# A change to a kernel

A Trainium2 kernel in Tile. Each change is traced through the code before it is run; then its result is given, and at the end why.

## The inputs

From the reference program:

~~~python
D_MODEL = 1024
BATCH = 1
SEQ = 1024
DEPTH = 1
DSA_PATTERNS = ((128, 1), (512, 4), (2048, 16))
DSA_GROUPS = 3
DSA_HEADS = 8
DSA_HEAD_DIM = 64
DSA_WIDTH = DSA_HEADS * DSA_HEAD_DIM
DSA_BLOCK = 128
ROPE_THETA = 10000.0
GDN_HEADS = 8
GDN_KEY_DIM = 64
GDN_VAL_DIM = 64
GDN_K_WIDTH = GDN_HEADS * GDN_KEY_DIM
GDN_V_WIDTH = GDN_HEADS * GDN_VAL_DIM
GDN_CONV = 4
GDN_CHUNK = 64
NORM_EPS = 1e-6
IN_SIZES = (
    DSA_GROUPS * 3 * DSA_WIDTH,
    DSA_WIDTH,
    2 * GDN_K_WIDTH + GDN_V_WIDTH,
    GDN_V_WIDTH,
    GDN_HEADS,
    GDN_HEADS,
    D_MODEL,
    D_MODEL,
)
IN_WIDTH = sum(IN_SIZES)
kernel_name = 'hybrid_dilated_attn_gated_deltanet_block'
_drawn_inputs = setup_inputs
def setup_inputs(seed: int = 0) -> dict:
    key = jax.random.key(seed)
    ks = jax.random.split(key, 12)
    f32 = jnp.float32
    x = jax.random.normal(ks[0], (BATCH, SEQ, D_MODEL), f32)
    norm_w = 1.0 + 0.05 * jax.random.normal(ks[1], (DEPTH, D_MODEL), f32)
    w_in = jax.random.normal(ks[2], (DEPTH, D_MODEL, IN_WIDTH), f32) * D_MODEL ** -0.5
    conv_w = jax.random.normal(ks[3], (DEPTH, GDN_CONV, 2 * GDN_K_WIDTH + GDN_V_WIDTH), f32) * GDN_CONV ** -0.5
    a_log = jnp.log(jax.random.uniform(ks[4], (DEPTH, GDN_HEADS), f32, 1.0, 16.0))
    dt_bias = 0.5 * jax.random.normal(ks[5], (DEPTH, GDN_HEADS), f32)
    gdn_norm_w = 1.0 + 0.05 * jax.random.normal(ks[6], (DEPTH, GDN_VAL_DIM), f32)
    w_up_a = jax.random.normal(ks[7], (DEPTH, DSA_WIDTH, D_MODEL), f32) * DSA_WIDTH ** -0.5
    w_up_b = jax.random.normal(ks[8], (DEPTH, GDN_V_WIDTH, D_MODEL), f32) * GDN_V_WIDTH ** -0.5
    w_out = jax.random.normal(ks[9], (DEPTH, D_MODEL, D_MODEL), f32) * D_MODEL ** -0.5
    final_norm_w = 1.0 + 0.05 * jax.random.normal(ks[10], (D_MODEL,), f32)
    return {'x': x, 'norm_w': norm_w, 'w_in': w_in, 'conv_w': conv_w, 'a_log': a_log,
            'dt_bias': dt_bias, 'gdn_norm_w': gdn_norm_w, 'w_up_a': w_up_a, 'w_up_b': w_up_b,
            'w_out': w_out, 'final_norm_w': final_norm_w}
def setup_inputs(seed=0):
    import zlib
    import numpy as np
    out = dict(_drawn_inputs(seed))
    spreads = {}
    factors = {'gdn_norm_w': 3.654}
    for name, (base, spread) in spreads.items():
        noise = np.random.default_rng([zlib.crc32(name.encode()), seed]).standard_normal(out[name].shape)
        drawn = base * np.exp(spread * noise) if base else spread * noise
        out[name] = jnp.asarray(drawn.astype(out[name].dtype))
    for name, factor in factors.items():
        out[name] = (out[name] * factor).astype(out[name].dtype)
    return out
~~~

## The kernel

This version passes the check below. Parts that the changes do not touch are left out, as marked.

~~~python
from contextlib import ExitStack
import numpy as np
import concourse.bass as bass
import concourse.tile as tile
from concourse import mybir
from concourse._compat import with_exitstack
F32 = mybir.dt.float32
F16 = mybir.dt.float16
BF16 = mybir.dt.bfloat16
AF = mybir.ActivationFunctionType
ALU = mybir.AluOpType
AX = mybir.AxisListType
PSUM = bass.MemoryType.PSUM
S = 1024
D = 1024
KT = 8
EPS = 1e-6
H_SCALE = 16.0
W_SCALE = 256.0
P_SCALE = 1.0 / (H_SCALE * W_SCALE)
NEG = -1.0e30
U_ATT = 0
U_GDN = 18
U_Z = 24
U_GATE = 28
N_UNITS = 36
RUNS = 32
SOLVE_LATER = 1500
FETCH = (8, 14)
ATT_LEAD = 6
ATT_PACE = (2, 2, 1)
ATT_PACE_LAST = (2, 1, 1)
V_LAG = 14
K_LAG = 4
Q_LAG = 10
PACE = (3, 2, 3)
OB_LAG = 12
MERGE_LAG = 1
T0 = 2
M_LAG = 12
def att_unit(g, hs, what):
    return U_ATT + (g * 2 + hs) * 3 + what
def gdn_unit(hb, what):
    return U_GDN + hb * 3 + what
@with_exitstack
def hybrid_block(ctx: ExitStack, tc: tile.TileContext, A, dbg=None):
    nc = tc.nc
    V, SC, PE, GP = nc.vector, nc.scalar, nc.tensor, nc.gpsimd
    def dump(name, ap):
        if dbg and name in dbg:
            nc.sync.dma_start(out=dbg[name], in_=ap)
    def STT(out, in0, scalar, in1, op0, op1, eng=None):
        (eng or V).scalar_tensor_tensor(out, in0, scalar, in1, op0=op0, op1=op1)
    def TT(out, in0, in1, op, eng=None):
        (eng or V).tensor_tensor(out, in0, in1, op)
    ctx.enter_context(tc.manual_schedule(engines={nc.tensor.engine}))
    base = ctx.enter_context(tc.tile_pool(name="base", bufs=1))
    ps = ctx.enter_context(tc.tile_pool(name="ps", bufs=1, space=PSUM))
    def bank(tag, bufs):
        return ps.tile([128, 512], F32, name=f"ps_{tag}", tag=tag, bufs=bufs)
    start = [ctx.enter_context(ExitStack()) for _ in range(2)]
    wst = ctx.enter_context(tc.tile_pool(name="wst", bufs=1))
    sp = start[0].enter_context(tc.tile_pool(name="start", bufs=1))
    spr = start[1].enter_context(tc.tile_pool(name="startr", bufs=1, side="right"))
    xt = sp.tile([128, 4, D], F32, name="xt")
    xs = {i: spr.tile([128, KT, 256], F32, name=f"xs{i}") for i in (2, 3)}
    nwr = spr.tile([128, D], F32, name="nwr")
    def load_xt(t, c):
        cs = slice(512 * c, 512 * c + 512)
        nc.sync.dma_start(out=xt[:, t, cs], in_=A["x"][t * 128:t * 128 + 128, cs])
    def load_x(i):
        for c in range(2):
            nc.sync.dma_start(out=xs[i][:, 4 * c:4 * c + 4], in_=A["xT"][i - 2, :, 4 * c:4 * c + 4])
# ... lines 74 to 76 left out
    cons = base.tile([128, A["cons"].shape[1]], F32, name="cons")
    nc.sync.dma_start(out=cons[:, :128 + KT], in_=A["cons"][:, :128 + KT])
    off = [0]
    def part(n):
        off[0] += n
        return cons[:, off[0] - n:off[0]]
# ... lines 83 to 94 left out
    hide_b = base.tile([128, 64], BF16, name="hide_b")
    ident_b = base.tile([128, 128], BF16, name="ident_b")
    cw = base.tile([128, 12, 4], F32, name="cw")
    epsc = base.tile([128, 1], F32, name="epsc")
    V.memset(epsc, EPS)
    onec = base.tile([128, 1], F32, name="onec")
    V.memset(onec, 1.0)
    h_hi = base.tile([128, KT, S], F16, name="h_hi", tag="h_hi")
    h_lo = base.tile([128, KT, S], F16, name="h_lo", tag="h_lo")
    nw16 = base.tile([128, KT], F32, name="nw16")
    V.tensor_scalar(nw16, normw, H_SCALE, None, op0=ALU.mult)
    first = base.tile([128, 1], F32, name="first")
    SC.activation(first, epsc, AF.Sqrt)
    def load_w(src, c, n=256, eng=None):
        st = wst.tile([128, 4, n], F32, name="wstage", tag="wstage", bufs=2)
        (eng or nc.gpsimd).dma_start(out=st, in_=src[:, 4 * c:4 * c + 4])
        return st
    def w_hi(st, hi, c):
        SC.activation(hi[:, 4 * c:4 * c + 4], st, AF.Copy, scale=W_SCALE)
    def w_lo(st, hi, lo, c):
        STT(lo[:, 4 * c:4 * c + 4], st, W_SCALE, hi[:, 4 * c:4 * c + 4], ALU.mult, ALU.subtract)
    def unit_tiles():
        return [wst.tile([128, KT, 256], F16, name=n, tag=n, bufs=2) for n in ("whi", "wlo")]
    def mm3_steps(out, w, mov, ks=range(KT), first=True, last=True):
        wh, wl = w
        mh, ml = mov
        ks = list(ks)
        for i, k in enumerate(ks):
            PE.matmul(out, lhsT=wh(k), rhs=mh(k), start=first and i == 0, stop=False, skip_group_check=True)
            PE.matmul(out, lhsT=wh(k), rhs=ml(k), start=False, stop=False, skip_group_check=True)
            PE.matmul(out, lhsT=wl(k), rhs=mh(k), start=False, stop=last and i == len(ks) - 1,
                      skip_group_check=True)
            yield
    def mm3(*a, **kw):
        for _ in mm3_steps(*a, **kw):
            pass
    def proj(w, ct, hf, out):
        hi, lo = w
        p = bank("mm", 3)
        cs, ts = slice(ct * 128, ct * 128 + 128), slice(hf * 512, hf * 512 + 512)
        n = 0
        for _ in mm3_steps(p, (lambda k: hi[:, k, cs], lambda k: lo[:, k, cs]),
                           (lambda k: h_hi[:, k, ts], lambda k: h_lo[:, k, ts])):
            n += 1
            if n == KT:
                out(p)
            yield
    class Feed:
        def __init__(self):
            self.units, self.done, self.cur, self.late, self.now = [], set(), None, [], 0
            self.w, self.fetched = {}, []
        def add(self, name, src, gen):
            self.units.append((name, src, gen))
        def later(self, n, fn):
            self.late.append((self.now + n, fn))
        def split(self, st, hi, lo, c):
            w_hi(st, hi, c)
            w_lo(st, hi, lo, c)
        def fetch(self, src, tiles, at):
            for c in range(2):
                with tc.high_priority():
                    st = load_w(src, c)
                if at:
                    self.later(at[c], lambda st=st, c=c: self.split(st, *tiles, c))
                else:
                    self.split(st, *tiles, c)
        def prefetch(self, i, at):
            if i < len(self.units) and i not in self.w:
                self.w[i] = unit_tiles()
                self.fetch(self.units[i][1], self.w[i], at)
# ... lines 165 to 184 left out
        def tick(self, n, limit=None):
            for _ in range(n):
                if limit in self.done or not self.step():
                    break
        def until(self, name):
            while name not in self.done:
                assert self.step()
        def run(self, main, limit=None):
            for n in main:
                self.tick(n, limit)
    feed = Feed()
    rr = base.tile([128, 8], F32, name="rr")
    diag = base.tile([128, 2, 128], F32, name="diag", tag="diag", bufs=1)
    def add_squares(i, acc, c):
        eng = GP
        for k in (4 * c, 4 * c + 2):
            dst = acc if k == 0 else sp.tile([128, 2, 256], F32, name="sq", tag="sq", bufs=2)
            SC.activation(dst, xs[i][:, k:k + 2], AF.Square)
            if k:
                TT(acc, acc, dst, ALU.add, eng)
        if c:
            TT(acc[:, 0], acc[:, 0], acc[:, 1], ALU.add, eng)
    def new_acc(i):
        return xt[:, i, 0:512].rearrange("p (a b) -> p a b", a=2)
    def rstd(i, acc):
        pr = bank("G", 2)
        for tt in range(2):
            PE.matmul(pr[:, tt:tt + 1], lhsT=acc[:, 0, tt * 128:tt * 128 + 128], rhs=ones[:, 0:1],
                      start=(tt == 0), stop=True, skip_group_check=True)
        r = rr[:, 2 * i:2 * i + 2]
        SC.activation(r, pr[:, 0:2], AF.Sqrt, bias=epsc, scale=1.0 / D)
        V.reciprocal(r, r)
        TT(diag, ident[:, None, :].to_broadcast([128, 2, 128]), r[:, :, None].to_broadcast([128, 2, 128]), ALU.mult)
    def spread(i):
        pb = bank("G", 2)
        PE.matmul(pb[:, :256], lhsT=ones, rhs=diag.rearrange("p a b -> p (a b)"), start=True, stop=True)
        return pb
    def scale_x(i, pb, c, eng=None):
        for k in range(4 * c, 4 * c + 4):
            x = xs[i][:, k]
            STT(x, x, nw16[:, k:k + 1], pb[:, :256], ALU.mult, ALU.mult, eng)
    def split_h(i, c, n=4):
        for k in range(4 * c, 4 * c + 4, n):
            x, hl = xs[i][:, k:k + n], [h[:, k:k + n, i * 256:i * 256 + 256] for h in (h_hi, h_lo)]
            SC.copy(hl[0], x)
            TT(hl[1], x, hl[0], ALU.subtract)
    def quarter(p, w, ct, i):
        cs, ts = slice(ct * 128, ct * 128 + 128), slice(i * 256, i * 256 + 256)
        mm3(p[:, i % 2 * 256:i % 2 * 256 + 256], (lambda k: w[0][:, k, cs], lambda k: w[1][:, k, cs]),
            (lambda k: h_hi[:, k, ts], lambda k: h_lo[:, k, ts]), first=(i % 2 == 0))
    def rstd_rows(t):
        for c in range(2):
            junk = sp.tile([128, 2, 256], F32, name="sq", tag="sq", bufs=2).rearrange("p a b -> p (a b)")
            SC.activation(junk, xt[:, t, 512 * c:512 * c + 512], AF.Square, accum_out=ss[:, 2 * t + c:2 * t + c + 1])
        s0, s1 = ss[:, 2 * t:2 * t + 1], ss[:, 2 * t + 1:2 * t + 2]
        SC.activation(s0, s0, AF.Identity, bias=epsc, scale=1.0 / D)
        SC.activation(s1, s1, AF.Sqrt, bias=s0, scale=1.0 / D)
        V.reciprocal(s1, s1)
    def scale_rows(t):
        for c in range(2):
            x, n = xt[:, t, 512 * c:512 * c + 512], nwr[:, 512 * c:512 * c + 512]
            STT(x, x, ss[:, 2 * t + 1:2 * t + 2], n, ALU.mult, ALU.mult)
    def turn_rows(t):
        pts = [bank("G", 2), bank("G", 2)]
        for k in range(KT):
            PE.transpose(pts[k // 4][:, k % 4 * 128:k % 4 * 128 + 128], xt[:, t, 128 * k:128 * k + 128], ident)
        return pts
    def split_rows(t, pts, cs=(0, 1)):
        for c in cs:
            p = pts[c].rearrange("p (k n) -> p k n", k=4)
            hi, lo = [h[:, 4 * c:4 * c + 4, t * 128:t * 128 + 128] for h in (h_hi, h_lo)]
            SC.activation(hi, p, AF.Copy, scale=H_SCALE)
            STT(lo, p, H_SCALE, hi, ALU.mult, ALU.subtract)
    def rows_product(ps_, w, t, c):
        ts = slice(t * 128, t * 128 + 128)
        for a, b in ((0, h_hi), (0, h_lo), (1, h_hi)):
            for ct in range(2):
                for k in range(4 * c, 4 * c + 4):
                    PE.matmul(ps_[ct][:, ts], lhsT=w[a][:, k, ct * 128:ct * 128 + 128], rhs=b[:, k, ts],
                              start=(a == 0 and b is h_hi and t == 0 and k == 0), stop=(a == 1 and k == KT - 1),
                              skip_group_check=True)
    src = [A["w"][att_unit(2, 0, i)] for i in range(2)]
# ... lines 267 to 278 left out
    ss = base.tile([128, 8], F32, name="ss0")
# ... lines 280 to 346 left out
    o4 = ctx.enter_context(tc.tile_pool(name="o4", bufs=1))
    oT = {}
    def new_oT(br, ct, pool):
        oT[br, ct] = pool.tile([128, S], F32, name=f"oT{br}{ct}", tag=f"oT{br}", bufs=5)
# ... lines 351 to 355 left out
    kp = kp_.enter_context(tc.tile_pool(name="keys", bufs=1, side="right"))
    kT = [kp.tile([128, 16, 64], F32, name=f"kT{c}") for c in range(4)]
    att = ctx.enter_context(ExitStack())
    ap = att.enter_context(tc.tile_pool(name="att", bufs=1, side="right"))
    ropex = ctx.enter_context(ExitStack())
    ropex.enter_context(tc.tile_pool(name="gap", bufs=1)).tile([128, 512], F32, name="gap")
    rp = ropex.enter_context(tc.tile_pool(name="rope", bufs=1))
    tabs = rp.tile([128, 2, S], F32, name="tabs")
    nc.sync.dma_start(out=tabs, in_=A["tabs"])
    amask = ap.tile([128, 384], F32, name="amask")
    nc.sync.dma_start(out=amask, in_=A["amask"])
    DIL = (1, 4, 8)
    def rope_evict(p, ct, offset=None):
        with tc.high_priority(offset=offset):
            x = rp.tile([128, 512], F32, name="rx", tag=f"rx{ct}", bufs=2)
            SC.copy(x, p)
        return x
    def rope_half(g, pt, hf, ab, offset=0):
        d = DIL[g]
        ts = slice(hf * 512, hf * 512 + 512)
        with tc.high_priority(offset=offset):
            cos, sin = tabs[:, 0, ts], tabs[:, 1, ts]
            for n, (u, v, op) in (("A", (0, 1, ALU.subtract)), ("B", (1, 0, ALU.add))):
                t1 = rp.tile([128, 512], F32, name="rt1", tag="rt1", bufs=1)
                t2 = rp.tile([128, 512], F32, name="rt2", tag="rt2", bufs=1)
                TT(t1, ab[u], cos, ALU.mult)
                TT(t2, ab[v], sin, ALU.mult)
                o = rp.tile([128, 512], F32, name="ro", tag="ro", bufs=2)
# ... lines 384 to 390 left out
    def rope_out(pt, pieces):
        with tc.high_priority():
            for name, dst in pieces:
                for hd in range(4):
                    for o in dst(hd):
                        nc.sync.dma_start(out=o, in_=pt[name][32 * hd:32 * hd + 32])
    def rope_tiles():
        return {n: rp.tile([128, S], F16, name=f"pc{n}", tag=f"pc{n}", bufs=1) for n in ("Ah", "Al", "Bh", "Bl")}
# ... lines 399 to 404 left out
                def out(p):
                    ab.append(rope_evict(p, len(ab)))
                    if len(ab) == 2:
                        rope_half(g, pt, hf, ab)
                        if hf == 1:
                            rope_out(pt, pieces)
# ... lines 411 to 413 left out
    def rope_first(g, ws, pieces):
        pts = [rope_tiles(), {}]
        for n in "AB":
            both = ap.tile([128, 2, S], F16, name=f"pk{n}", tag="Vh" if n == "A" else "Vl", bufs=2)
# ... lines 418 to 428 left out
    def qk_tiles():
        return (ap.tile([128, 4, S], F16, name="Qs", tag="Qs", bufs=2),
                ap.tile([128, 4, S], F16, name="Ks", tag="Ks", bufs=2),
                ap.tile([128, 2, S], F16, name="Kl", tag="Kl", bufs=2))
    def pieces_of(tiles, what):
        Q, K, Kl = tiles[:3]
        def qrow(base_even, base_odd):
            return lambda hd: [Q[b:b + 32, hd] for b in [base_even if hd % 2 == 0 else base_odd]]
        if what == 0:
            return [("Ah", qrow(0, 64)), ("Bh", qrow(32, 96)), ("Al", qrow(64, 0)), ("Bl", qrow(96, 32))]
        return [
            ("Ah", lambda hd: [K[0:32, hd], K[64:96, hd]]),
            ("Bh", lambda hd: [K[32:64, hd], K[96:128, hd]]),
            ("Al", lambda hd: [Kl[64 * (hd % 2):64 * (hd % 2) + 32, hd // 2]]),
            ("Bl", lambda hd: [Kl[64 * (hd % 2) + 32:64 * (hd % 2) + 64, hd // 2]]),
        ]
    def tok(g, h, k, j):
        if g == 0:
            return h[:, k, j * 128:j * 128 + 128]
        if g == 1:
            return h[:, k].rearrange("p (n r) -> p r n", r=4)[:, j // 2, 128 * (j % 2):128 * (j % 2) + 128]
        return h[:, k].rearrange("p (n r) -> p r n", r=8)[:, j]
    def v_unit(g, tiles):
        def gen(w):
            wh, wl = w
            Vh = ap.tile([128, 8, 256], F16, name="Vh", tag="Vh", bufs=2)
            Vl = ap.tile([128, 8, 256], F16, name="Vl", tag="Vl", bufs=2)
# ... lines 456 to 473 left out
    def att_run(g, hs, ts, pace):
# ... lines 475 to 477 left out
        def blocks(j):
            if g == 2:
                return [j]
            first = j == 0 if g == 0 else j % 2 == 0
            return [j] if first else [j - 1, j]
        def scores(s):
# ... lines 484 to 487 left out
            if par == 0:
                osbs[j] = ap.tile([128, 264], F32, name="osb", tag="osb", bufs=3)
# ... lines 490 to 501 left out
            P = ap.tile([128, 2, 256], F32, name="sm", tag="sm", bufs=2)
# ... lines 503 to 511 left out
        def turn(s):
            nk = len(blocks(steps[s][0]))
            P = Ps.pop(s)
# ... lines 515 to 520 left out
            th = ap.tile([128, 512], F16, name="th", tag="th", bufs=2)
            tl = ap.tile([128, 512], F16, name="tl", tag="tl", bufs=2)
# ... lines 523 to 569 left out
    def combine(hs, j, osb):
        rows = slice(j * 128, j * 128 + 128)
        og = ap.tile([128, 2, 264], F32, name="og", tag="og", bufs=2)
        for i, g in enumerate((1, 2)):
            nc.sync.dma_start(out=og[:, i], in_=dram[g, hs][rows])
        md = ap.tile([128, 3, 8], F32, name="md", tag="md", bufs=2)
        V.tensor_copy(md[:, 0], osb[:, 256:264])
        V.tensor_copy(md[:, 1:3], og[:, :, 256:264])
        sml = ap.tile([128, 3, 4], F32, name="sml", tag="sml", bufs=2)
        f = ap.tile([128, 3, 4], F32, name="f", tag="f", bufs=2)
        mx = ap.tile([128, 3, 4], F32, name="mx", tag="mx", bufs=2)
# ... lines 581 to 583 left out
        SC.activation(f, sml, AF.Exp, scale=-1.0)
# ... lines 585 to 589 left out
        def hv(x):
            return x.rearrange("p (h v) -> p h v", v=64)
        for i, src in ((1, og[:, 0, :256]), (2, og[:, 1, :256]), (0, osb[:, :256])):
            TT(hv(src), hv(src), f[:, i, :, None].to_broadcast([128, 4, 64]), ALU.mult)
        acc = ap.tile([128, 256], F32, name="acc", tag="acc", bufs=2)
        TT(acc, og[:, 0, :256], og[:, 1, :256], ALU.add)
        TT(acc, acc, osb[:, :256], ALU.add)
        def turn_out():
            pt = bank("G", 2)
            for c in range(2):
                PE.transpose(pt[:, c * 128:c * 128 + 128], acc[:, c * 128:c * 128 + 128], ident)
            for c in range(2):
                SC.copy(oT["a", 2 * hs + c][:, rows], pt[:, c * 128:c * 128 + 128])
        return turn_out
    wba = wst.tile([128, 4, 256], F32, name="wba", tag="wstage", bufs=2)[:, 0, :128].rearrange("p (k c) -> p k c", c=16)
    nc.gpsimd.dma_start(out=wba, in_=A["w_ba"])
    wbas = base.tile([128, KT, 32], F16, name="wbas", tag="diag", bufs=1)
# ... lines 607 to 611 left out
    def gate_unit(i, out):
        br, u = ("a", i) if i < 4 else ("b", i - 4)
        def gen(w):
            for c in range(2):
                for hf in range(2):
                    def take(p):
                        with tc.high_priority():
                            out(br, 2 * u + c, hf, p)
                    yield from proj(w, c, hf, take)
        feed.add(("gate", i), A["w"][U_GATE + i], gen)
    def gate_spill(br, dt, hf, p):
        if hf == 0:
            gsp[br, dt] = tc.dram_tile([128, S], F32, name=f"gsp{br}{dt}")
        t = gpool[0].tile([128, 512], F32, name="gst", tag=gpool[1], bufs=2)
        SC.activation(t, p, AF.Tanh, scale=0.5 * P_SCALE)
        nc.sync.dma_start(out=gsp[br, dt][:, hf * 512:hf * 512 + 512], in_=t)
    def gate_keep(pool, tag, bufs):
        def f(br, dt, hf, p):
            if hf == 0:
                sig[br, dt] = pool().tile([128, S], F32, name=f"sg{br}{dt}", tag=tag, bufs=bufs)
            SC.activation(sig[br, dt][:, hf * 512:hf * 512 + 512], p, AF.Tanh, scale=0.5 * P_SCALE)
        return f
    sets = [(g, hs) for g in (2, 1, 0) for hs in range(2)]
    tiles = {}
    def tiles_of(s):
        def get():
            if s not in tiles:
                tiles[s] = list(qk_tiles())
            return tiles[s]
        return get
    for s in sets:
        src = [A["w"][att_unit(*s, i)] for i in range(3)]
# ... lines 644 to 663 left out
    pp_ = pctx.enter_context(tc.tile_pool(name="gpre", bufs=1))
    gpool[:] = pp_, "gst"
    def conv_unit(hb, what, dst_of, then=None):
        def gen(w):
            for c in range(2):
# ... lines 669 to 671 left out
                for hf in range(2):
                    def take(p):
                        with tc.high_priority():
                            xc = pp_.tile([128, 515], F32, name="xc", tag="xc", bufs=2)
                            if hf == 0:
                                V.memset(xc[:, 0:3], 0.0)
                            else:
                                V.tensor_copy(xc[:, 0:3], last[0][:, 512:515])
                            SC.copy(xc[:, 3:515], p)
                            a = pp_.tile([128, 512], F32, name="ca", tag="ca", bufs=2)
                            SC.activation(a, p, AF.Copy, scale=cw[:, cidx, 3:4])
                            for j in (2, 1, 0):
                                STT(a, xc[:, j:j + 512], cw[:, cidx, j:j + 1], a, ALU.mult, ALU.add)
                            th = pp_.tile([128, 512], F32, name="cth", tag="cth", bufs=1)
# ... lines 686 to 688 left out
                        last.append(xc)
                        if hf == 1 and then:
                            then(c, dst)
                    yield from proj(w, c, hf, take)
# ... lines 693 to 695 left out
    for hb in range(2):
        conv_unit(hb, 1, lambda c, hb=hb: kT[2 * hb + c])
    ba = pp_.tile([128, 8, 16], F32, name="ba")
    pba = bank("mm", 3)
    for t in range(8):
        tk = slice(t * 128, t * 128 + 128)
        for k in range(KT):
            PE.matmul(pba[:, t * 32:t * 32 + 32], lhsT=h_hi[:, k, tk], rhs=wbas[:, k], start=(t == 0 and k == 0),
                      stop=False, skip_group_check=True)
            PE.matmul(pba[:, t * 32:t * 32 + 16], lhsT=h_lo[:, k, tk], rhs=wbas[:, k, 0:16], start=False,
                      stop=(k == KT - 1), skip_group_check=True)
        feed.tick(1)
    pv = pba[:, :256].rearrange("p (t c) -> p t c", c=32)
    SC.activation(ba, pv[:, :, 16:32], AF.Copy, scale=P_SCALE)
    STT(ba, pv[:, :, 0:16], P_SCALE, ba, ALU.mult, ALU.add)
    beta = kp.tile([128, 8, 8], F32, name="beta")
    gg = kp.tile([128, 8, 8], F32, name="gg")
    tmpa = pp_.tile([128, 8, 8], F32, name="tmpa")
# ... lines 714 to 718 left out
    SC.activation(tmpa, tmpa, AF.Exp, scale=-1.0)
    SC.activation(tmpa, tmpa, AF.Ln, bias=onec)
    STT(gg, gg, 0.0, tmpa, ALU.max, ALU.add)
    ea = pp_.tile([128, 8], F32, name="ea")
    SC.activation(ea, alog, AF.Exp)
    STT(gg, gg, -1.0, ea[:, None, :].to_broadcast([128, 8, 8]), ALU.mult, ALU.mult)
    eG = kp.tile([128, 8, 8], F32, name="eG")
    eGl = kp.tile([128, 8, 8], F32, name="eGl")
    dec = kp.tile([128, 8, 2, 4], F32, name="dec")
    feed.tick(5)
    pg = bank("G", 2)
    ggf = gg.rearrange("p t h -> p (t h)")
    PE.matmul(pg[:, 0:64], lhsT=upto, rhs=ggf, start=True, stop=True, skip_group_check=True)
    PE.matmul(pg[:, 64:128], lhsT=later, rhs=ggf, start=False, stop=True, skip_group_check=True)
    gx = pp_.tile([128, 8, 2, 8], F32, name="gx")
    for c2 in range(2):
        V.tensor_scalar(gx[:, :, c2], gg, half_ind[:, c2:c2 + 1], None, op0=ALU.mult)
    ones64 = pp_.tile([128, 64], F32, name="ones64")
    V.memset(ones64, 1.0)
    for h2 in range(2):
        PE.matmul(pg[64 * h2:64 * h2 + 64, 128:192], lhsT=ones64,
                  rhs=gx.rearrange("p t c (q e) -> p (t c) q e", e=2)[:, :, :, h2],
                  start=False, stop=True, skip_group_check=True)
    SC.activation(eG.rearrange("p t h -> p (t h)"), pg[:, 0:64], AF.Exp)
    SC.activation(eGl.rearrange("p t h -> p (t h)"), pg[:, 64:128], AF.Exp)
    SC.activation(dec.rearrange("p t c q -> p (t c q)"), pg[:, 128:192], AF.Exp)
    for n, t_ in (("beta", beta), ("gg", gg), ("eG", eG), ("eGl", eGl), ("dec", dec)):
        dump(n, t_)
    feed.tick(ATT_LEAD)
# ... lines 748 to 752 left out
    gp = gctx.enter_context(tc.tile_pool(name="gdn", bufs=1, side="right"))
    p2_ = pctx.enter_context(tc.tile_pool(name="gpre2", bufs=1))
    def bc(x, n):
        return x[..., None].to_broadcast(list(x.shape) + [n])
    qT = [gp.tile([128, 16, 64], F32, name=f"qT{c}") for c in range(4)]
    E = [gp.tile([128, 8, 2, 2, 64], F32, name=f"E{hb}") for hb in range(2)]
    MT = [gp.tile([128, 8, 2, 2, 64], F32, name=f"MT{hb}") for hb in range(2)]
    Sb = gp.tile([128, 4, 128], F32, name="Sb")
    GP.memset(Sb, 0.0)
    Rv = gp.tile([128, 8, 8, 64], F32, name="Rv")
    kss = gp.tile([128, 8, 4], F32, name="kss")
    rk = gp.tile([128, 8, 8], F32, name="rk")
    rq = gp.tile([128, 8, 8], F32, name="rq")
    brk = gp.tile([128, 8, 8], F32, name="brk")
    bgk = gp.tile([128, 8, 8], F32, name="bgk")
    def rnorm(dst, ssum, post):
        SC.activation(ssum, ssum, AF.Sqrt, bias=epsc)
        V.reciprocal(dst, ssum)
        if post != 1.0:
            V.tensor_scalar(dst, dst, post, None, op0=ALU.mult)
    def heads_h2(x):
        return x.rearrange("p t (q e) -> p t e q", e=2)
    def decay(hb):
        gh = heads_h2(gg[:, :, 4 * hb:4 * hb + 4])
        for t in range(8):
            gm = p2_.tile([128, 2, 2, 64], F32, name="gm", tag="gm", bufs=2)
            TT(gm, bc(gh[:, t], 64), upto64[:, None, None, :].to_broadcast([128, 2, 2, 64]), ALU.mult)
            p = bank("G", 2)
            PE.matmul(p[:, :256], lhsT=later, rhs=gm.rearrange("p a b c -> p (a b c)"), start=True, stop=False)
            PE.matmul(p[:, :256], lhsT=ident_b, rhs=hide_b[:, None, :].to_broadcast([128, 4, 64]),
                      start=False, stop=True)
            SC.activation(E[hb][:, t].rearrange("p a b c -> p (a b c)"), p[:, :256], AF.Exp)
            feed.tick(2)
    def sumsq(hb, src, dst):
        for t0 in range(0, 8, 2):
            p = bank("S", 2)
            for t in (0, 1):
                for c in range(2):
                    o = (2 * t + c) * 128
                    PE.transpose(p[:, o:o + 128],
                                 src[2 * hb + c][:, 2 * (t0 + t):2 * (t0 + t) + 2].rearrange("p c i -> p (c i)"), ident)
            SC.activation(p, p, AF.Square)
            V.tensor_reduce(dst[:, t0:t0 + 2], p.rearrange("p (t h c) -> p t h c", t=2, c=64), AX.X, ALU.add)
            feed.tick(2)
    def pairs(hb, src, dst):
        for t0 in (0, 4):
            for h2 in range(2):
                p = bank("G", 2)
                rows = slice(64 * h2, 64 * h2 + 64)
                for tt in range(4):
                    for c in range(2):
                        for c2 in range(2):
                            ch = 2 * (t0 + tt) + c2
                            o = (tt * 2 + c) * 64
                            PE.matmul(p[64 * c2:64 * c2 + 64, o:o + 64], lhsT=kT[2 * hb + c][rows, ch],
                                      rhs=src[2 * hb + c][rows, ch], start=(tt == 0 and c == 0), stop=True,
                                      skip_group_check=True)
                fl = lambda x: x[:, t0:t0 + 4, h2].rearrange("p t q i -> p t (q i)")
                TT(fl(dst), p.rearrange("p (t m) -> p t m", t=4), fl(E[hb]), ALU.mult)
                feed.tick(2)
    def keys_side(hb):
        hsl = slice(4 * hb, 4 * hb + 4)
        sumsq(hb, kT, kss)
        rnorm(rk[:, :, hsl], kss, 1.0)
        TT(brk[:, :, hsl], rk[:, :, hsl], beta[:, :, hsl], ALU.mult)
        TT(bgk[:, :, hsl], brk[:, :, hsl], eG[:, :, hsl], ALU.mult)
        pack = p2_.tile([128, 2, 8, 4], F32, name="pack", tag="pack", bufs=1)
        for i, x in enumerate((brk, rk)):
            V.tensor_copy(pack[:, i].rearrange("p t (e q) -> p t e q", e=2), heads_h2(x[:, :, hsl]))
        pairs(hb, kT, MT[hb])
        m_d = tc.dram_tile([4, 32, 32, 32], F32, name=f"m_d{hb}")
        for kb in range(4):
# ... lines 825 to 830 left out
        packT = p2_.tile([64, 128], F32, name="packT", tag="packT", bufs=1)
        SC.copy(packT, pp[0:64, 0:128])
        sc_d = tc.dram_tile([2, 4, 32, 32], F32, name=f"sc_d{hb}")
        for i in range(2):
            nc.sync.dma_start(out=sc_d[i].rearrange("k n i -> n k i"),
                              in_=packT[32 * i:32 * i + 32].rearrange("p (k i) -> p k i", i=32))
        bsc = p2_.tile([128, 2, 32], F32, name="bsc", tag="bsc", bufs=2)
        nc.sync.dma_start(out=bsc, in_=sc_d.rearrange("a k n i -> (k n) a i"))
        return m_d, bsc
    def solve(hb, m_d, bsc):
        As = p2_.tile([128, 32, 32], F32, name="As", tag="As", bufs=1)
# ... lines 842 to 844 left out
        X = p2_.tile([128, 32, 32], F32, name="X", tag="X", bufs=1)
        GP.memset(X, 0.0)
        GP.memset(X.rearrange("p a b -> p (a b)")[:, ::33], 1.0)
        for k in range(31):
            n = 31 - k
            tmp = p2_.tile([128, 256], F32, name="stmp", tag="stmp", bufs=1)
            tv = tmp[:, :(k + 1) * n].rearrange("p (a b) -> p a b", b=n)
            TT(tv, As[:, k:k + 1, k + 1:].to_broadcast([128, k + 1, n]),
               X[:, :k + 1, k:k + 1].to_broadcast([128, k + 1, n]), ALU.mult)
            TT(X[:, :k + 1, k + 1:], X[:, :k + 1, k + 1:], tv, ALU.subtract)
        T1 = p2_.tile([128, 32, 32], F32, name="T1", tag="As", bufs=1)
        STT(T1, X.rearrange("p j i -> p i j"), -1.0, bsc[:, 1, :, None].to_broadcast([128, 32, 32]),
# ... lines 857 to 862 left out
    def merge(hb, u_d, t_d):
        U = MT[hb]
        T1p = p2_.tile([128, 8, 4, 32], F32, name="T1p", tag="T1p", bufs=1)
# ... lines 866 to 872 left out
        def left(t):
            py = bank("S", 2)
            for h in range(4):
                for c2 in range(2):
                    r = 64 * c2
                    PE.matmul(py[r + 32:r + 64, h * 32:h * 32 + 32],
                              lhsT=U[r:r + 32, t, h // 2, h % 2, 32:64], rhs=T1p[r:r + 32, t, h],
                              start=(h == 0), stop=True, skip_group_check=True)
            Y = p2_.tile([128, 4, 32], F32, name="Y", tag="Y", bufs=MERGE_LAG + 1)
            bh = brk[:, t, 4 * hb:4 * hb + 4].rearrange("p (q e) -> p e q", e=2)
            for c2 in range(2):
                r = slice(64 * c2 + 32, 64 * c2 + 64)
                with tc.high_priority():
                  TT(Y[r].rearrange("p (e q) i -> p e q i", e=2),
                   py[r, :128].rearrange("p (e q i) -> p e q i", e=2, q=2), bc(bh[r], 32), ALU.mult)
            return Y
        def right(t, Y):
            pu = bank("O", 1)
            for h in range(4):
                for c2 in range(2):
                    r = 64 * c2
                    PE.matmul(pu[r:r + 32, h * 32:h * 32 + 32], lhsT=Y[r + 32:r + 64, h],
                              rhs=U[r + 32:r + 64, t, h // 2, h % 2, 32:64],
                              start=(h == 0), stop=True, skip_group_check=True)
            for c2 in range(2):
                r = slice(64 * c2, 64 * c2 + 32)
                with tc.high_priority():
                  SC.copy(U[r, t, :, :, 32:64], pu[r, :128].rearrange("p (e q i) -> p e q i", e=2, q=2))
        Ys = {}
        for t in range(8 + MERGE_LAG):
            if t < 8:
# ... lines 904 to 908 left out
    def values(hb):
        def then(c, vT):
            h0 = 4 * hb + 2 * c
            def turn(t0):
                p = bank("O", 1)
                for tt in range(4):
                    PE.transpose(p[:, tt * 128:tt * 128 + 128],
                                 vT[:, 2 * (t0 + tt):2 * (t0 + tt) + 2].rearrange("p c i -> p (c i)"), ident)
                TT(Rv[:, t0:t0 + 4, h0:h0 + 2], p.rearrange("p (t h v) -> p t h v", t=4, v=64),
                   bc(beta[:, t0:t0 + 4, h0:h0 + 2], 64), ALU.mult)
            feed.later(V_LAG, lambda: turn(0))
            feed.later(V_LAG + 3, lambda: turn(4))
        conv_unit(hb, 2, lambda c: p2_.tile([128, 16, 64], F32, name="vT", tag="vT", bufs=2), then)
# ... lines 922 to 924 left out
    for hb in range(2):
        conv_unit(hb, 0, lambda c, hb=hb: qT[2 * hb + c])
    gate_unit(5, gate_spill)
    side, solved = [], []
    for hb in range(2):
        decay(hb)
    for hb in range(2):
        feed.until(("gdn", hb, 1))
        feed.tick(K_LAG)
        side.append(keys_side(hb))
        with tc.high_priority(offset=-SOLVE_LATER):
            solved.append(solve(hb, *side[hb]))
    feed.until(("gdn", 1, 2))
    feed.tick(M_LAG)
    merge(0, *solved[0])
    for hb in range(2):
        feed.until(("gdn", hb, 0))
        if hb:
            merge(1, *solved[1])
        else:
            feed.tick(Q_LAG)
        pairs(hb, qT, E[hb])
        sumsq(hb, qT, rq[:, :, 4 * hb:4 * hb + 4])
    feed.until(("gate", 5))
    assert not feed.late
    at, U = E, MT
    pctx.close()
    cctx = ctx.enter_context(ExitStack())
    cp = cctx.enter_context(tc.tile_pool(name="chain", bufs=1, side="right"))
    fp = ctx.enter_context(tc.tile_pool(name="fin", bufs=1))
    fpb = ctx.enter_context(tc.tile_pool(name="finb", bufs=1))
    osp = {}
    zs = {}
    def z_unit(br, u, take):
        def gen(w):
            for c in range(2):
                for hf in range(2):
                    def out(p):
                        take(br, 2 * u + c, hf, p)
                    yield from proj(w, c, hf, out)
        feed.add(("z", br, u), A["w"][U_Z + 2 * (br == "b") + u], gen)
    def z_silu(out, p):
        with tc.high_priority():
            th = fp.tile([128, 512], F32, name="zt", tag="zt", bufs=1)
            SC.activation(th, p, AF.Tanh, scale=0.5 * P_SCALE)
            STT(out, th, 1.0, p, ALU.add, ALU.mult)
    def z_now(br, ct, hf, p):
        ts = slice(hf * 512, hf * 512 + 512)
        gate = fp.tile([128, 512], F32, name="zs", tag="zs", bufs=2)
        z_silu(gate, p)
        STT(gate, gate, 0.5 * P_SCALE * H_SCALE, oT[br, ct][:, ts], ALU.mult, ALU.mult)
        if hf == 0:
            osp[br, ct] = o4.tile([128, 2, S], F16, name=f"os{br}{ct}", tag=f"oT{br}", bufs=5)
        n = osp[br, ct]
        SC.copy(n[:, 0, ts], gate)
        TT(n[:, 1, ts], gate, n[:, 0, ts], ALU.subtract)
    def z_keep(br, ct, hf, p):
        if hf == 0:
            zs[ct] = fpb.tile([128, S], F32, name=f"zb{ct}", tag="oTb", bufs=5)
        z_silu(zs[ct][:, hf * 512:hf * 512 + 512], p)
# ... lines 985 to 990 left out
    oss = gp.tile([128, 8, 8], F32, name="oss")
    ob = Rv
    def pv(x):
        return x.rearrange("p (h v) -> p h v", v=64)
    for t in range(8):
# ... lines 996 to 998 left out
        for c in range(4):
            PE.transpose(pkt[:, c * 128:c * 128 + 128],
                         kT[c][:, 2 * t:2 * t + 2].rearrange("p c i -> p (c i)"), ident)
        kdec = cp.tile([128, 8, 64], F32, name="kdec", tag="kdec", bufs=1)
        with tc.high_priority():
            TT(kdec, pv(pkt), bc(eGl[:, t], 64), ALU.mult)
        oq = cp.tile([128, 8, 64], F32, name="oq", tag="oq", bufs=1)
        vn = cp.tile([128, 8, 64], F32, name="vn", tag="vn", bufs=2)
        for c2 in range(2):
            ch = 2 * t + c2
            r = slice(64 * c2, 64 * c2 + 64)
            z = Rv[:, 0] if ch == 0 else cp.tile([128, 8, 64], F32, name="z", tag="z", bufs=1)
            if ch:
              pk = bank("S", 2)
              for c in range(4):
                PE.matmul(pk[r, c * 128:c * 128 + 128], lhsT=kT[c][:, ch], rhs=Sb[:, c],
                          start=(c == 0), stop=True, skip_group_check=True)
              pq = bank("S", 2)
              for c in range(4):
                PE.matmul(pq[r, c * 128:c * 128 + 128], lhsT=qT[c][:, ch], rhs=Sb[:, c],
                          start=(c == 0), stop=True, skip_group_check=True)
              with tc.high_priority():
                TT(z[r], pv(pk[r]), bc(bgk[r, t], 64), ALU.mult)
                TT(z[r], Rv[r, t], z[r], ALU.subtract)
              TT(oq[r], pv(pq[r]), bc(eG[r, t], 64), ALU.mult)
              TT(Sb, Sb, bc(dec[:, t, c2], 128), ALU.mult)
            else:
                GP.memset(oq[r], 0.0)
            feed.tick(PACE[0])
            pvn = bank("O", 1)
            for h in range(8):
                PE.matmul(pvn[r, h * 64:h * 64 + 64], lhsT=U[h // 4][r, t, h % 2, (h % 4) // 2], rhs=z[r, h],
                          start=(h == 0), stop=True, skip_group_check=True)
            with tc.high_priority():
                TT(vn[r], pv(pvn[r]), bc(rk[r, t], 64), ALU.mult)
            feed.tick(PACE[1])
            pS = bank("S", 2)
            for c in range(4):
                PE.matmul(pS[:, c * 128:c * 128 + 128], lhsT=kdec[r, 2 * c:2 * c + 2].rearrange("p h v -> p (h v)"),
                          rhs=vn[r, 2 * c:2 * c + 2], start=(c == 0), stop=True, skip_group_check=True)
            with tc.high_priority():
                for h2 in range(2):
                    rr = slice(64 * h2, 64 * h2 + 64)
                    TT(Sb[rr, :, rr], Sb[rr, :, rr], pS[rr].rearrange("p (c v) -> p c v", v=128)[:, :, rr], ALU.add)
            feed.tick(PACE[2])
        po = bank("G", 2)
        for c2 in range(2):
            r = slice(64 * c2, 64 * c2 + 64)
            for h in range(8):
                PE.matmul(po[r, h * 64:h * 64 + 64], lhsT=at[h // 4][r, t, h % 2, (h % 4) // 2], rhs=vn[r, h],
                          start=(h == 0), stop=True, skip_group_check=True)
        TT(ob[:, t], oq, pv(po), ALU.add)
        sq = cp.tile([128, 8, 64], F32, name="gsq2", tag="gsq2", bufs=1)
        SC.activation(sq, ob[:, t], AF.Square)
        V.tensor_reduce(oss[:, t], sq, AX.X, ALU.add)
    fac = gp.tile([128, 8, 8], F32, name="fac")
    TT(fac, rq, rq, ALU.mult)
    STT(fac, fac, 1.0 / 64.0, oss, ALU.mult, ALU.mult)
    SC.activation(fac, fac, AF.Sqrt, bias=epsc)
    V.reciprocal(fac, fac)
    TT(fac, fac, rq, ALU.mult)
    for t in range(8):
        TT(ob[:, t], ob[:, t], bc(fac[:, t], 64), ALU.mult)
    feed.tick(OB_LAG)
    for hf in range(2):
        for ct in range(4):
            ts = slice(hf * 512, hf * 512 + 512)
            p = bank("G", 2)
            for t in range(4):
# ... lines 1068 to 1070 left out
            n = osp["b", ct] if ("b", ct) in osp else fpb.tile([128, 2, S], F16, name=f"osb{ct}", tag="oTb", bufs=5)
            osp["b", ct] = n
            sc = 0.5 * P_SCALE * H_SCALE
            SC.activation(n[:, 0, ts], zs[ct][:, ts], AF.Copy, scale=sc)
            STT(n[:, 1, ts], zs[ct][:, ts], sc, n[:, 0, ts], ALU.mult, ALU.subtract)
            feed.tick(2)
    feed.until(("gate", 6))
# ... lines 1078 to 1080 left out
    fp2 = ctx.enter_context(tc.tile_pool(name="fin2", bufs=1))
    NR = 10
    gate_unit(7, gate_keep(lambda: fp2, "sgk", 2))
    for br, dt in sorted(gsp, key=lambda x: x[::-1]):
        sig[br, dt] = fp2.tile([128, S], F32, name=f"sg{br}{dt}", tag="sg2", bufs=NR)
        nc.sync.dma_start(out=sig[br, dt], in_=gsp[br, dt])
    m_hi = base.tile([128, KT, S], F16, name="m_hi", tag="h_hi")
    m_lo = base.tile([128, KT, S], F16, name="m_lo", tag="h_lo")
    wo_hi = fp2.tile([128, KT, D], F16, name="wo_hi")
    wo_lo = fp2.tile([128, KT, D], F16, name="wo_lo")
    def up_unit(u):
        def gen(w):
            wh, wl = w
            for c in range(2):
                dt = 2 * u + c
                cs = slice(c * 128, c * 128 + 128)
                if u < 2:
                    uu = 2 * u + c
                    us = slice(uu * 256, uu * 256 + 256)
                    feed.fetch(A["w_out"][uu], [wo_hi[:, :, us], wo_lo[:, :, us]], (10, 13))
                for hf in range(2):
                    ts = slice(hf * 512, hf * 512 + 512)
                    for bi, br in enumerate("ab"):
                        p = bank("S", 2) if bi == 0 else bank("mm", 3)
                        for i, _ in enumerate(mm3_steps(
                                p, (lambda k: wh[:, k, cs], lambda k: wl[:, k, cs]),
                                (lambda k: osp[br, k - 4 * bi][:, 0, ts], lambda k: osp[br, k - 4 * bi][:, 1, ts]),
                                ks=range(4 * bi, 4 * bi + 4))):
                            if i == 3:
                                STT(sig[br, dt][:, ts], sig[br, dt][:, ts], 1.0, p, ALU.add, ALU.mult)
                            if i == 3 and bi:
                                m = sig["a", dt][:, ts]
                                TT(m, m, sig["b", dt][:, ts], ALU.add)
                                sc = 0.5 * P_SCALE * H_SCALE
                                SC.activation(m_hi[:, dt, ts], m, AF.Copy, scale=sc)
                                STT(m_lo[:, dt, ts], m, sc, m_hi[:, dt, ts], ALU.mult, ALU.subtract)
                            yield
        feed.add(("up", u), A["w_up"][u], gen)
# ... lines 1119 to 1121 left out
    fw = fp2.tile([128, D], F32, name="fw")
    nc.sync.dma_start(out=fw, in_=A["fnw"])
    for t in range(8):
        tk = slice(t * 128, t * 128 + 128)
        xr = fp2.tile([128, D], F32, name="xr", tag="sg2", bufs=NR)
        nc.sync.dma_start(out=xr, in_=A["x"][tk])
        ss = fp2.tile([128, 4], F32, name="ss", tag="ss", bufs=2)
        junk = fp2.tile([128, 512], F32, name="junk", tag="sg2", bufs=NR)
# ... lines 1130 to 1141 left out
def _constants():
    f = np.float32
    p = np.arange(128)
    same = (p[:, None] // 64) == (p[None, :] // 64)
# ... lines 1146 to 1158 left out
    tabs = np.stack([np.tile(np.cos(ang).T, (4, 1)), np.tile(np.sin(ang).T, (4, 1))], axis=1) * sc
# ... lines 1160 to 1184 left out
def _layout(x, norm_w, w_in, conv_w, a_log, dt_bias, gdn_norm_w, w_up_a, w_up_b, w_out, final_norm_w):
# ... lines 1186 to 1189 left out
    cons = np.concatenate([
# ... lines 1191 to 1196 left out
        np.tile(np.asarray(gdn_norm_w)[0], 2).reshape(128, 1),
# ... lines 1198 to 1215 left out
def kernel(**inputs):
    import concourse.bacc as _bacc
    from concourse.bass_utils import run_bass_kernel_spmd as _run
    arrays = _layout(**inputs)
    nc = _bacc.Bacc("TRN2", target_bir_lowering=False, num_devices=1)
    aps = {n: nc.dram_tensor(f"in_{n}", a.shape, mybir.dt.from_np(a.dtype), kind="ExternalInput").ap()
           for n, a in arrays.items()}
    aps["out"] = nc.dram_tensor("out_0", (S, D), F32, kind="ExternalOutput").ap()
    with tile.TileContext(nc) as tc:
        hybrid_block(tc, aps)
    r = _run(nc, [{f"in_{n}": a for n, a in arrays.items()}], core_ids=[0])
    return r.results[0]["out_0"].reshape(1, S, D)
~~~

## The check

Each version is built for the chip and then run in the instruction-level simulator with its race detector on. The run must end, and the outputs must be finite and agree with the reference within bounds. A version can fail by a data race, a semaphore race, a deadlock, NaN or inf, wrong values, a read of memory that it has not written, or a refusal by the build. The simulator fills memory that was never written with NaN and refuses most reads of bytes that still belong to an earlier tile. Tile gives a tile its slot at its first write; tiles of one tag take their slots in the order in which the code first writes them, while other ready work may be reordered; a deadlock over slots is found when the kernel is built.

## Change 1, to the kernel above

~~~diff
--- before.py
+++ after.py
@@ -757,7 +757,7 @@
     qT = [gp.tile([128, 16, 64], F32, name=f"qT{c}") for c in range(4)]
     E = [gp.tile([128, 8, 2, 2, 64], F32, name=f"E{hb}") for hb in range(2)]
     MT = [gp.tile([128, 8, 2, 2, 64], F32, name=f"MT{hb}") for hb in range(2)]
-    Sb = gp.tile([128, 4, 128], F32, name="Sb")
+    Sb = gp.tile([128, 4, 64], F32, name="Sb")
     GP.memset(Sb, 0.0)
     Rv = gp.tile([128, 8, 8, 64], F32, name="Rv")
     kss = gp.tile([128, 8, 4], F32, name="kss")
@@ -883,7 +883,7 @@
             for c2 in range(2):
                 r = slice(64 * c2 + 32, 64 * c2 + 64)
                 with tc.high_priority():
-                  TT(Y[r].rearrange("p (e q) i -> p e q i", e=2),
+                    TT(Y[r].rearrange("p (e q) i -> p e q i", e=2),
                    py[r, :128].rearrange("p (e q i) -> p e q i", e=2, q=2), bc(bh[r], 32), ALU.mult)
             return Y
         def right(t, Y):
@@ -897,7 +897,7 @@
             for c2 in range(2):
                 r = slice(64 * c2, 64 * c2 + 32)
                 with tc.high_priority():
-                  SC.copy(U[r, t, :, :, 32:64], pu[r, :128].rearrange("p (e q i) -> p e q i", e=2, q=2))
+                    SC.copy(U[r, t, :, :, 32:64], pu[r, :128].rearrange("p (e q i) -> p e q i", e=2, q=2))
         Ys = {}
         for t in range(8 + MERGE_LAG):
             if t < 8:
@@ -1007,21 +1007,20 @@
         for c2 in range(2):
             ch = 2 * t + c2
             r = slice(64 * c2, 64 * c2 + 64)
-            z = Rv[:, 0] if ch == 0 else cp.tile([128, 8, 64], F32, name="z", tag="z", bufs=1)
+            z = Rv[:, 0]
             if ch:
-              pk = bank("S", 2)
-              for c in range(4):
-                PE.matmul(pk[r, c * 128:c * 128 + 128], lhsT=kT[c][:, ch], rhs=Sb[:, c],
-                          start=(c == 0), stop=True, skip_group_check=True)
-              pq = bank("S", 2)
-              for c in range(4):
-                PE.matmul(pq[r, c * 128:c * 128 + 128], lhsT=qT[c][:, ch], rhs=Sb[:, c],
-                          start=(c == 0), stop=True, skip_group_check=True)
-              with tc.high_priority():
-                TT(z[r], pv(pk[r]), bc(bgk[r, t], 64), ALU.mult)
-                TT(z[r], Rv[r, t], z[r], ALU.subtract)
-              TT(oq[r], pv(pq[r]), bc(eG[r, t], 64), ALU.mult)
-              TT(Sb, Sb, bc(dec[:, t, c2], 128), ALU.mult)
+                z = cp.tile([128, 8, 64], F32, name="z", tag="z", bufs=1)
+                pk, pq = [bank("S", 2), bank("S", 2)]
+                for p, src in ((pk, kT), (pq, qT)):
+                    for h in range(8):
+                        e = slice(64 * (h % 2), 64 * (h % 2) + 64)
+                        PE.matmul(p[r, h * 64:h * 64 + 64], lhsT=src[h // 2][e, ch], rhs=Sb[e, h // 2],
+                                  start=(h == 0), stop=True, skip_group_check=True)
+                with tc.high_priority():
+                    TT(z[r], pv(pk[r]), bc(bgk[r, t], 64), ALU.mult)
+                    TT(z[r], Rv[r, t], z[r], ALU.subtract)
+                TT(oq[r], pv(pq[r]), bc(eG[r, t], 64), ALU.mult)
+                TT(Sb, Sb, bc(dec[:, t, c2], 64), ALU.mult)
             else:
                 GP.memset(oq[r], 0.0)
             feed.tick(PACE[0])
@@ -1033,13 +1032,12 @@
                 TT(vn[r], pv(pvn[r]), bc(rk[r, t], 64), ALU.mult)
             feed.tick(PACE[1])
             pS = bank("S", 2)
-            for c in range(4):
-                PE.matmul(pS[:, c * 128:c * 128 + 128], lhsT=kdec[r, 2 * c:2 * c + 2].rearrange("p h v -> p (h v)"),
-                          rhs=vn[r, 2 * c:2 * c + 2], start=(c == 0), stop=True, skip_group_check=True)
+            for h in range(8):
+                e = slice(64 * (h % 2), 64 * (h % 2) + 64)
+                PE.matmul(pS[e, h // 2 * 64:h // 2 * 64 + 64], lhsT=kdec[r, h], rhs=vn[r, h],
+                          start=(h < 2), stop=True, skip_group_check=True)
             with tc.high_priority():
-                for h2 in range(2):
-                    rr = slice(64 * h2, 64 * h2 + 64)
-                    TT(Sb[rr, :, rr], Sb[rr, :, rr], pS[rr].rearrange("p (c v) -> p c v", v=128)[:, :, rr], ALU.add)
+                TT(Sb, Sb, pS[:, :256].rearrange("p (c v) -> p c v", v=64), ALU.add)
             feed.tick(PACE[2])
         po = bank("G", 2)
         for c2 in range(2):
~~~

### Trace

1. The hunks, in order.
   - `Sb` shrinks from `[128, 4, 128]` to `[128, 4, 64]`, in pool `gp`.
   - `left(t)` and `right(t, Y)` in `merge` are re-indented under `with tc.high_priority():`.
   - `z` is first `Rv[:, 0]`, then rebound to the "z" tile when `ch` is not 0.
   - `pk` and `pq` (tag "S", 2 bufs) are filled by 8 matmuls each. The operands are `src[h // 2][e, ch]` and `Sb[e, h // 2]`, the output `p[r, h * 64:h * 64 + 64]`.
   - The decay of `Sb` broadcasts over 64 instead of 128.
   - `pS` (tag "S") is filled by 8 matmuls into `pS[e, h // 2 * 64:...]`, and one add updates `Sb`.

2. Re-indentation. Each `with` body is still one statement, and the continuation line of the `TT` lies inside parentheses, where indentation is free. The same instructions are traced at the same priority.

3. Does the smaller `Sb` still hold the state? Head h = 2q + e sits in partitions 64e to 64e+63 at index q. The old state was 128 by 128 per pair, and the update touched only the diagonal blocks `Sb[rr, :, rr]`, so the rest stayed at the memset zero. The new form keeps the two diagonal blocks stacked by partition. `GP.memset(Sb, 0.0)` covers the whole new tile before any read. The tile falls from 2048 to 1024 bytes per partition, so no space question arises.

4. The decay `TT(Sb, Sb, bc(dec[:, t, c2], 64), ALU.mult)`. `dec` is `[128, 8, 2, 4]`, so `dec[:, t, c2]` is `[128, 4]` and broadcasts to `[128, 4, 64]`, which equals `Sb`. The earlier matmul writes partitions 64*h2 to 64*h2+63 from heads picked by `[:, :, :, h2]`, so partition half and head parity agree.

5. `z` at the first trip. With t = 0, c2 = 0, ch = 0, `z = Rv[:, 0]`, as before. At ch = 1 the "z" tile is allocated, and both `TT` lines write and read rows 64 to 127, the rows that `pvn` then reads through `z[r, h]`. At ch = 15 the same happens with t = 7. The values and order are unchanged.

6. Bank slots. `pk, pq = [bank("S", 2), bank("S", 2)]` creates both handles early, but a slot is given at the first write. The loop over `p, src` writes all of `pk` and then begins `pq`, the old order. `pS` follows and needs one of the two slots back; `pk` is released by the `z` product and `pq` by the `oq` product, neither of which needs `pS`. No slot cycle appears.

7. The `pS` product. For h = 0, `e` is 0:64, columns 0 to 63; h = 1 takes partitions 64 to 127, columns 0 to 63; h = 7 takes partitions 64 to 127, columns 192 to 255. Does `start=(h < 2)` clear too much? A starting matmul clears the bits of the bank only on the quadrants it writes: h = 0 clears quadrants 0 and 1, h = 1 clears 2 and 3. Later heads write other columns with the bits clear and overwrite. All 256 columns on 128 partitions are written before `pS[:, :256]` is read. Every matmul of a trip takes `kdec[r, h]` and `vn[r, h]`, with the same `r`, so all share one row position in the array and differ only by column tile. This place is sound.

8. The `pk` product by values. For ch = 1, `r` is 64:128. h = 0 uses `kT[0][0:64, 1]` as a 64 by 64 stationary operand and `Sb[0:64, 0]` as moving operand, into columns 0 to 63. h = 1 uses `kT[0][64:128, 1]` and `Sb[64:128, 0]`, into columns 64 to 127. h = 7 uses `kT[3][64:128, 1]` and `Sb[64:128, 3]`, into columns 448 to 511. Operand partitions match pairwise, and `start=(h == 0)` clears the bits of quadrants 2 and 3 once; the other heads overwrite their own columns. The numbers would be those of the old block-diagonal product, and `pq` follows the same pattern with `qT`.

9. The `pk` product by array position. The row tile follows from where the stationary and moving operands start in SBUF: partition 0 for even h, partition 64 for odd h. The column tile follows from where the output starts: `r`, the same for all eight heads of a trip. So h = 0 is tile (0, 64) and h = 1 is tile (64, 64) at ch = 1, and (0, 0) against (64, 0) at ch = 2. Both write the same bank on the same two quadrants, in different columns.

10. Does queue order close this? The Trainium skill's PSUM page states that different row tiles cannot access one PSUM bank at the same time, that software has to synchronise them, and that two such TensorE writes into one bank × quadrant were measured to raise the collision error, even though the columns are disjoint. Its TensorE page states that matmuls on distinct row groups run concurrently, starting about 4 ns apart. Completion in program order therefore does not keep their writes apart in time.

11. Is there anything between h = 0 and h = 1 that orders them? The printed loop emits only the eight `PE.matmul` calls, with no `feed.tick`, no other engine's read and no dependency between the column ranges. Tile gives two TensorE instructions only queue order, which is enough except across row tiles, and here both parities share `p`. The old loop used all 128 rows (`kT[c][:, ch]`, `Sb[:, c]`), so only one row position existed.

12. Comparison with other half-height products. In `pairs`, `rows` is fixed for a whole bank `p`, one bank per `h2`. In `left`, row starts 0 and 64 write quadrants 1 and 3; in `right`, row starts 32 and 96 write quadrants 0 and 2. In `po`, row halves write matching output halves. None puts two row tiles into one bank × quadrant, so these places do not contradict the finding.

13. Weighing. Values, flags, shapes, slots and initial contents all close. The names `src`, `p` and `e` are rebound in the function's scope; no printed deferred call reads them from there, though lines left out in `up_unit`, `values` and others cannot be checked. What remains open is the alternation of row tiles 0 and 64 within `pk` and `pq`, met from ch = 1 on and in all 15 trips with `ch` nonzero. The forecast is a PSUM bank conflict between TensorE writes, reported as a data race.

Verdict before the run: it fails with a data race (chance of passing: 10 in 100).

### Result

The version failed with a data race.

~~~text
PsumBankConflict: PSUM bank conflict (core 0): PE WRITE(ps_S_10429) and the earlier PE WRITE(ps_S_10429) both use PSUM bank 4, partitions 64-95, and nothing orders them: the earlier instruction is PE instruction #11465 and engine PE is only synchronized with PE instructions through #11446. PSUM collision: two Tensor Engine matmuls from different row tiles (stationary operands at SBUF partitions 0 and 64, tiling mode 64x64) write the same PSUM bank quadrant (partitions 64-127 and 64-127) without ordering. The PE array runs different row tiles of one tiling mode concurrently; on trn2 this is NRT error 1004 (PSUM_COLLISION) at 4 or more fp32 columns per matmul and silently wrong sums at 1-2 columns.
Prior Instruction I-10431 :  PE Matmult wait:S[DVE_49]>=1223 out=[dt.float32@ps_S_10429_set+32768:[[512, 64], [1, 64]]] in=[dt.float32@Sb_7958_set:[[256, 64], [1, 64]], dt.float32@kT0_740_set+64:[[1024, 64], [1, 64]]] start_tensor_calc=True stop_tensor_calc=True tile_size=(64, 64) tile_position=(0, 64) 
Current Instruction I-10432 :  PE Matmult out=[dt.float32@ps_S_10429_set+32832:[[512, 64], [1, 64]]] in=[dt.float32@Sb_7958_set+16384:[[256, 64], [1, 64]], dt.float32@kT0_740_set+65600:[[1024, 64], [1, 64]]] start_tensor_calc=False stop_tensor_calc=True tile_size=(64, 64) tile_position=(64, 64) 
~~~

## Trying a fix

Step 11 found this fault. I-10431 and I-10432 are h = 0 and h = 1 of `pk` at ch = 1: stationary `kT0`, partitions 0 and 64, both writing ps_S_10429, bank 4, partitions 64-127. A repair must give each head parity its own bank for both products.

~~~diff
--- before.py
+++ after.py
@@ -1011,14 +1011,19 @@
             if ch:
                 z = cp.tile([128, 8, 64], F32, name="z", tag="z", bufs=1)
-                pk, pq = [bank("S", 2), bank("S", 2)]
-                for p, src in ((pk, kT), (pq, qT)):
-                    for h in range(8):
-                        e = slice(64 * (h % 2), 64 * (h % 2) + 64)
-                        PE.matmul(p[r, h * 64:h * 64 + 64], lhsT=src[h // 2][e, ch], rhs=Sb[e, h // 2],
-                                  start=(h == 0), stop=True, skip_group_check=True)
+                ph = [bank("S", 2), bank("S", 2)]
+                for h2 in range(2):
+                    e = slice(64 * h2, 64 * h2 + 64)
+                    for n, src in enumerate((kT, qT)):
+                        for c in range(4):
+                            PE.matmul(ph[h2][r, n * 256 + c * 64:n * 256 + c * 64 + 64], lhsT=src[c][e, ch],
+                                      rhs=Sb[e, c], start=(n == 0 and c == 0), stop=True, skip_group_check=True)
                 with tc.high_priority():
-                    TT(z[r], pv(pk[r]), bc(bgk[r, t], 64), ALU.mult)
+                    for h2 in range(2):
+                        TT(z[r].rearrange("p (q e) v -> p q e v", e=2)[:, :, h2], pv(ph[h2][r, 0:256]),
+                           bc(heads_h2(bgk[r])[:, t, h2], 64), ALU.mult)
                     TT(z[r], Rv[r, t], z[r], ALU.subtract)
-                TT(oq[r], pv(pq[r]), bc(eG[r, t], 64), ALU.mult)
+                for h2 in range(2):
+                    TT(oq[r].rearrange("p (q e) v -> p q e v", e=2)[:, :, h2], pv(ph[h2][r, 256:512]),
+                       bc(heads_h2(eG[r])[:, t, h2], 64), ALU.mult)
                 TT(Sb, Sb, bc(dec[:, t, c2], 64), ALU.mult)
             else:
~~~

Each S bank now receives one row tile: four key and four query products of 64 columns, exactly 512. Its first matmul clears the bits and the rest overwrite disjoint columns. Two banks still suffice, and their reads precede `pS`, so no slot cycle arises. Head h = 2q + h2 pairs with index q in `z`, `oq`, `bgk` and `eG`. The risk lies in the strided half views and in a fault hidden until now; both look small. Chance of passing: 88 in 100.

The patched version passed the check.

The run confirms that one bank per head parity removes the conflict and that the half views and halved `Sb` agree; the patched version was not run on a chip. It cures the fault. "A repair must give each head parity its own bank" is too strong: an ordering between the row tiles would also do. What changes is the waiting: the `z` product needed only the eight matmuls of `pk`. Now its first half can still run while the second bank is filled, but each half also waits for the query products of its own bank.

## Why change 1 failed

The deciding rule is on the Trainium skill's PSUM page: different row tiles may not write one bank quadrant at the same time, and software must order them. Before the change, `kT[c][:, ch]` and `Sb[:, c]` used all 128 rows, so one row position served each bank. The same fault is expected on the chip: that page measures error 1004 at 4 or more fp32 columns per matmul, and here there are 64. No chip run is shown.

The trace in hindsight. Steps 9 to 11 decided it.

One clause overreaches. Step 10 says the row-tile collision was measured "even though the columns are disjoint"; the PSUM page reports disjoint columns for pairs of different engines, and for row tiles gives only column counts. The message closes that gap for the checker, with outputs at +32768 and +32832.

The patched version keeps the halved `Sb`, its decay over 64 and the whole `pS` product with its tag "S", so steps 3, 4 and 7 hold in the simulator. Step 13 also names `up_unit` among the places with lines left out, but that function is printed without a gap from its `def` to its `feed.add`. The rest of step 13's doubt about rebound names rested on left-out lines; the patched version still rebinds `src` and `e`, and passes. No second fault was named.

To carry over. When a full-height matmul is split into half-height ones, list for each PSUM bank the start partitions of the stationary operands: two different row tiles of one tiling mode must not write the same bank and quadrant without an ordering, even in disjoint columns.
